# A change to a kernel

A Trainium2 kernel in raw Bass. Each change is traced through the code before it is run; then its result is given, and at the end why.

## The inputs

From the reference program:

~~~python
D_MODEL = 1024
BATCH = 1
SEQ = 512
DEPTH = 2
CTX_LEN = 256
GRID_W = 64
N_MIXERS = 4
GROUP_W = D_MODEL // N_MIXERS
D_MIX = GROUP_W * N_MIXERS
HEAD_DIM = 64
HG_DK = 64
HG_DV = 64
HG_HEADS = GROUP_W // HG_DV
HG_CHUNK = 64
GA_HEADS = GROUP_W // HEAD_DIM
GA_KV = GA_HEADS // 2
DF_V = 64
DF_QK = DF_V // 2
DF_HEADS = GROUP_W // DF_V
WN_HEADS = GROUP_W // HEAD_DIM
WN_KV = WN_HEADS // 2
WINDOW = 128
Q_BLOCK = 128
ROPE_THETA = 10000.0
LN_EPS = 1e-5
RMS_EPS = 1e-6
IN_WIDTHS = (
    HG_HEADS * HG_DK, HG_HEADS * HG_DV, HG_HEADS * HG_DK, HG_HEADS * HG_DK,
    GA_HEADS * HEAD_DIM, GA_KV * HEAD_DIM, GA_KV * HEAD_DIM,
    DF_HEADS * 2 * DF_QK, DF_HEADS * 2 * DF_QK, DF_HEADS * DF_V,
    WN_HEADS * HEAD_DIM, WN_KV * HEAD_DIM, WN_KV * HEAD_DIM,
    D_MIX,
)
IN_WIDTH = sum(IN_WIDTHS)
SPLIT_AT = tuple(int(v) for v in np.cumsum(IN_WIDTHS)[:-1])
DEPTH_2 = 1
MIX_W = D_MODEL // N_MIXERS
N_Q_HEADS = MIX_W // HEAD_DIM
N_KV_HEADS = 2
GMLP_GROUPS = 4
def setup_inputs(seed=0):
    out = dict(first_inputs(seed))
    for name, value in second_inputs(seed + 1).items():
        if name != "x":
            out[name + "_2"] = value
    return out
def setup_inputs(seed=0):
    import zlib
    import numpy as np
    out = dict(_drawn_inputs(seed))
    spreads = {}
    factors = {'ctx': 2.81,
     'b_ada': 4.551,
     'hg_lb_logits': 8.0,
     'hg_norm_g': 23.847,
     'ga_q_norm_g': 27.336,
     'ga_k_norm_g': 26.377,
     'df_lambda': 5.825,
     'df_subln_g': 35.593,
     'wn_sink': 64.0}
    for name, (base, spread) in spreads.items():
        noise = np.random.default_rng([zlib.crc32(name.encode()), seed]).standard_normal(out[name].shape)
        drawn = base * np.exp(spread * noise) if base else spread * noise
        out[name] = __import__('jax').numpy.asarray(drawn.astype(out[name].dtype))
    for name, factor in factors.items():
        out[name] = (out[name] * factor).astype(out[name].dtype)
    return out
~~~

## The kernel

This version passes the check below. Parts that the changes do not touch are left out, as marked.

~~~python
import math
from contextlib import ExitStack
import numpy as np
import concourse.bass as bass
from concourse import mybir
from concourse.alu_op_type import AluOpType as ALU
F32 = mybir.dt.float32
U8 = mybir.dt.uint8
I32 = mybir.dt.int32
F32R = mybir.dt.float32r
ACT = mybir.ActivationFunctionType
AX = mybir.AxisListType.X
P = 128
D = 1024
KT = D // P
SEQ, CTX = 512, 256
TOK = SEQ + CTX
LT, CT = SEQ // P, CTX // P
TT = LT + CT
DEPTH = 2
GRID_W = 64
# ... lines 22 to 58 left out
    def at(self, *name):
        assert name in self.value or not self.counted, name
        return self.sem, self.value.get(name, 1)
# ... lines 62 to 73 left out
    def at(self, *name):
        assert name in self.value or not self.counted, name
        return self.sem, self.value.get(name, 1)
# ... lines 77 to 97 left out
def alongside(main, n_main, filler, n_filler):
    done = 0
    for i, _ in enumerate(main):
        while done * n_main < (i + 1) * n_filler:
            if next(filler, None) is None:
# ... lines 103 to 106 left out
def run(stream):
    for _ in stream:
        pass
# ... lines 110 to 117 left out
def list_weights(ring, a):
# ... lines 119 to 129 left out
    for l in range(DEPTH):
# ... lines 131 to 141 left out
        rows(("g0", l), w, C_G, 512)
        rows(("g1", l), w, C_G + 512, 512)
# ... lines 144 to 158 left out
        for half in range(2):
# ... lines 160 to 173 left out
def build(nc, a, out):
    ctx = ExitStack()
    with ctx:
# ... lines 177 to 202 left out
        at = 0
# ... lines 204 to 208 left out
        R_HT, R_WORK, R_V, R_G, R_QK, R_RING, R_TMP = regions
# ... lines 210 to 230 left out
        def bank(b):
            return psum[:, b, :]
# ... lines 233 to 267 left out
        yt_hi = part(R_HT.start, KT * TOK).rearrange("p (k t) -> p k t", k=KT)
        yt_lo = parts(R_G.start, TT, D)
# ... lines 270 to 341 left out
        mm_done, turn_done = steps("products_by_pe"), steps("transposes_by_pe")
# ... lines 343 to 356 left out
        gate_act = steps("gate_rows_by_act")
        y_act, y_dve = steps("y_turned_by_act"), steps("y_turned_by_dve")
# ... lines 359 to 405 left out
        WIDTH = {"ai": 256, "b": 512, "c": 512, "cv": 256, "d": 512, "g0": 512, "g1": 512, "out0": 512, "out1": 512,
# ... lines 407 to 469 left out
        def head_before(l, k, i):
# ... lines 471 to 473 left out
            steps_ = attention_steps(l)
            k = [j for j in range(len(steps_)) if head_number(l, j) <= n][-1]
            kind, m, e = steps_[k]
# ... lines 477 to 494 left out
        def turn_banks(l):
            steps_, place = attention_steps(l), {}
            uses = [("q", 0)]
            for i in range(len(steps_) + 4):
                if i + 2 < len(steps_) and steps_[i + 2][2] == 0:
                    uses.append(("q", tile_number(l, i + 2)))
                if 0 <= i - 2 < len(steps_):
                    uses = uses + [("t", i - 2) + x for x in turns_of(l, i - 2)]
                if 0 <= i - 4 < len(steps_) and steps_[i - 4][2] == last_e(steps_[i - 4][0]):
# ... lines 504 to 552 left out
        def tensor_program(pe):
            free = {}
            def bank_free(b, steps_value):
                free[b] = steps_value
# ... lines 557 to 563 left out
            def keep_going(b, n):
                for _ in range(n):
                    pe.matmul(bank(b)[:, 0:P], ident[:], ident[:], start=True, stop=True)
# ... lines 567 to 570 left out
            def ada(parts_):
                for l, n in parts_:
# ... lines 573 to 581 left out
                    bank_free(0, [ada_act.at("row", l, n)])
# ... lines 583 to 585 left out
                    pe.wait_ge(*ada_act.at("row", l, n))
                    transposes(raw[n % 2], 4, b).then_inc(turn_done(("ada", l, n)), 1)
                    bank_free(b, [ada_dve.at("column", l, n)])
                    yield True
            def modulate(l, m, x_tile):
                if l == 0:
                    pe.wait_ge(*x_loads[m].at(m))
                for half in range(2):
# ... lines 594 to 596 left out
                    bank_free(b, [(h_dve if half and l == 0 else h_act).at("h", l, m)])
# ... lines 598 to 618 left out
            def scan_inputs(l, t):
                for name, s, t0, t1 in hg_tiles(l):
# ... lines 621 to 629 left out
                    bank_free(b, [scan_dve.at("q", l, t, s) if name == "q" else scan_act.at(name, l, t, s)])
            def scan(l, t):
                banks = scan_banks(l)
                def level_mm(level, keys, queries, evacuated):
                    for g in range(0, scan_groups(l), 2):
# ... lines 635 to 644 left out
                        for hh in range(2):
                            bank_free(banks["level", level, g + hh], [evacuated(g + hh)])
                def turn_rows_of(src, tiles, use, at_src=0):
# ... lines 648 to 652 left out
                    bank_free(b, [scan_act.at("rows", l, t, *use)])
                def make_states(use, sums):
# ... lines 655 to 657 left out
                    for i, terms in enumerate(sums):
                        for n, (row, s) in enumerate(terms):
                            mm = pe.matmul(bank(b)[:, i * P:(i + 1) * P], key_rows[:, row, :], v_a[:, s, t * P:(t + 1) * P], start=n == 0, stop=n == len(terms) - 1)
                    mm.then_inc(scan_mm(("state", l, t) + use), 1)
                    bank_free(b, [scan_act.at("state", l, t, *use)])
# ... lines 663 to 679 left out
                pe.wait_ge(*rows_act.at("row", "ai", l, TT - 1))
# ... lines 681 to 692 left out
                for j in range(last_q_of(l)):
# ... lines 694 to 700 left out
                    bank_free(b, [scan_act.at("o", l, t, j)])
                yield True
            def turn_keys(l, tag, m):
# ... lines 704 to 709 left out
                bank_free(b, [keys_act.at("k", tag, l, m)])
            def stream(l, t):
                tiles = stream_tiles(t)
                for p, (tag, m) in enumerate(tiles):
# ... lines 714 to 721 left out
                    bank_free(b, [rows_act.at("row", tag, l, m)])
# ... lines 723 to 729 left out
            def gate(l, n):
                tag = "g%d" % n
                for m in range(last_q_of(l)):
                    open_bank(0)
                    yield from product_pieces(tag, l, m, 0, h_t, m == last_q_of(l) - 1, m == 0)
                    bank_free(0, [gate_act.at("row", tag, l, m)])
# ... lines 736 to 739 left out
            def prepare(l, k, banks):
# ... lines 741 to 750 left out
                bank_free(b, [qt_act.at("q", l, n)])
            def scores(l, k):
# ... lines 753 to 774 left out
                for j in range(2):
                    bank_free(map_bank(l, k, j), [soft_act.at("p", l, k, j)])
            def turn_weights(l, k, which, banks):
                kind, m, e = attention_steps(l)[k]
                blocks = blocks_of(kind, m)
                for i, half in which:
# ... lines 781 to 787 left out
                    bank_free(b, [turn_read(l, k, i, half)])
            def sum_values(l, k):
# ... lines 790 to 798 left out
                    for half in range((len(blocks) + 2) // 3):
                        pe.wait_ge(*turn_read(l, k_, i, half))
                for x, (_, w, s) in enumerate(blocks):
                    for j, (k_, i, h) in enumerate(heads):
                        mm = pe.matmul(bank(b)[64 * j:64 * j + 64, u * P:(u + 1) * P], value(kind, s, h), head_turned(l, k_, i)[0:w, x * P:(x + 1) * P],
                                       start=x == 0, stop=x == len(blocks) - 1)
                mm.then_inc(att_mm(("v", l, k)), 1)
                if e == last_e(kind):
                    bank_free(b, [ot_act.at("o", l, tile_number(l, k))])
            def turn_heads(l, k, banks):
                n = tile_number(l, k)
                b = banks["o", n]
                open_bank(b)
                pe.wait_ge(*ot_act.at("o", l, n))
                transposes((heads_t_2 if l == 2 else heads_t)[:, n % 2, :], 2, b).then_inc(turn_done(("o", l, n)), 1)
                bank_free(b, [o_dve.at("o", l, n)])
            def attend(l):
                steps_, banks = attention_steps(l), turn_banks(l)
                prepare(l, 0, banks)
                for i in range(len(steps_) + 4):
                    if i + 2 < len(steps_) and steps_[i + 2][2] == 0:
                        prepare(l, i + 2, banks)
                    if l == 2 and i == 0:
                        open_bank(map_bank(l, 0, 0))
                        keep_going(map_bank(l, 0, 0), 4)
                    if i < len(steps_):
                        scores(l, i)
                    turns = turns_of(l, i - 2) if 0 <= i - 2 < len(steps_) else []
                    if turns:
                        turn_weights(l, i - 2, turns[0:2], banks)
                    if 0 <= i - 3 < len(steps_):
                        sum_values(l, i - 3)
                    if turns:
                        turn_weights(l, i - 2, turns[2:], banks)
                    if 0 <= i - 4 < len(steps_) and steps_[i - 4][2] == last_e(steps_[i - 4][0]):
                        turn_heads(l, i - 4, banks)
                    yield True
            def turn_y(l, m):
                for half in range(2):
# ... lines 838 to 845 stand in the diff
            def spread_gate(l, v):
                for half in range(2):
                    open_bank(2 + half)
                    pe.wait_ge(*bc_dve.at("diag", l, v, half))
                    pe.matmul(bank(2 + half), ones, diag[:, 4 * half:4 * half + 4, :].rearrange("p i n -> p (i n)"),
                              start=True, stop=True).then_inc(turn_done(("gate", l, v, half)), 1)
                    bank_free(2 + half, [bc_act.at("gate", l, v, half)])
            def out_tile(l, n, m, ks):
                last, tag, b = m == last_q_of(l) - 1, "out%d" % n, m % 4
                for k in ks:
                    hi, lo = out_parts(l, 4 * n + k // 2)
                    if m == 0 and k % 2 == 0:
                        pe.wait_ge(*lo_dve.at(out_key(l, 4 * n + k // 2)))
                    if n == 0 and k % 4 == 0:
                        pe.wait_ge(*y_dve.at("y", l, m, k // 4))
                    y_hi_, y_lo_ = yt_hi[:, k, m * P:(m + 1) * P], yt_lo[m][:, k * P:(k + 1) * P]
                    pe.matmul(bank(b), y_lo_, hi[:, k % 2, :], start=k == 0, stop=False)
                    pe.matmul(bank(b), y_hi_, lo[:, k % 2, :], start=False, stop=False)
                    mm = pe.matmul(bank(b), y_hi_, hi[:, k % 2, :], start=False, stop=k == KT - 1)
                    if last and k % 2:
                        mm.then_inc(mm_done(("weights", ring.number(tag, l, k // 2))), 1)
                    if not last and k == KT - 1:
# ... lines 868 to 879 stand in the diff
                    out_tile(l, 0, m, range(amid, KT))
                    bank_free(m % 4, [tail_dve.at("read", l, 0, m)])
                    if m < (2 if l < DEPTH - 1 else 1):
                        spread_gate(l, m)
                for m in range(last_q):
                    open_bank(m % 4)
                    out_tile(l, 1, m, range(KT))
                    bank_free(m % 4, [tail_dve.at("read", l, 1, m)])
                    if m >= 1 and l < DEPTH - 1:
                        pe.wait_ge(*tail_dve.at("z", l, m - 1))
                        modulate(l + 1, m - 1, z[:, m - 1, :])
            def layer(l):
                for t in range(2):
                    beside = stream(l, t)
                    for m in range(AHEAD):
                        if t == 0 and l == 0 and m + 2 < TT:
                            modulate(0, m + 2, stage_x[m + 2])
                        next(beside)
                        if t == 0 and l > 0 and m == 0:
                            pe.wait_ge(*tail_dve.at("z", l - 1, TT - 1))
                            modulate(l, TT - 1, z[:, TT - 1, :])
                    scan_inputs(l, t)
                    next(beside)
# ... lines 903 to 908 stand in the diff
                for m in range(LT):
                    for half in range(2):
                        b = turned_bank(which, m, half)
                        open_bank(b)
                        if half == 0:
                            keep_going(b, ((0, 14, 28, 4), (0, 13, 13, 4))[which][m])
                        pe.wait_ge(*rms_act.at("row", which, m))
                        transposes(raw[half], 4, b).then_inc(turn_done(("xn", which, m, half)), 1)
                        bank_free(b, [(rms_act, rms_dve)[half].at("xn", which, m)])
            def feature_mm(i, b):
                open_bank(b)
                pe.wait_ge(*lo_dve.at(("fm", i)))
                hi, lo = parts_2(("fm", i))
                if i == 2:
                    keep_going(b, 6)
                for k in range(KT):
                    if i == 2:
                        pe.wait_ge(*xlo_dve.at("x", k))
                    mm = product_3(bank(b)[:, 0:SEQ], hi[:, k, :], lo[:, k, :], x_hi[k], x_lo[k], k == 0, k == KT - 1)
                mm.then_inc(mm_done(("weights", ring.number("fm", i))), 1)
            def product_rows_2(tag, m):
                b, rows = m % 2, slice(m * P, (m + 1) * P)
                per = SLOT // WIDTH[tag]
                for k in range(KT):
                    key = (tag, 2, k // per)
                    if tag == "ng":
                        if m == 0 and k == 0:
                            pe.wait_ge(*ring.landed(*key))
                        w = ring.view(*key)[:, k, :]
                        pe.matmul(bank(b)[:, 0:P], x_lo[k][:, rows].bitcast(F32), w, start=k == 0, stop=False)
                        mm = pe.matmul(bank(b)[:, 0:P], x_hi[k][:, rows].bitcast(F32), w, start=False, stop=k == KT - 1)
                    else:
                        if m == 0 and k % per == 0:
                            pe.wait_ge(*lo_dve.at(key))
                        hi, lo = parts_2(key)
                        w_hi, w_lo = hi[:, k % per, :], lo[:, k % per, :]
                        dst = bank(b)[:, 0:WIDTH[tag]]
                        pe.matmul(dst, x_lo[k][:, rows], w_hi, start=k == 0, stop=False)
                        pe.matmul(dst, x_hi[k][:, rows], w_lo, start=False, stop=False)
# ... lines 948 to 952 left out
            def turn_rows(src, name, m):
                open_bank(4 + m % 2)
                transposes(src[:, m, :], 2, 4 + m % 2).then_inc(turn_done(("y2", name, m)), 1)
                bank_free(4 + m % 2, [yt_act.at("y2", name, m)])
            def later_2(due):
                p, what, m = due
                if what == "mix":
# ... lines 960 to 965 left out
                    bank_free(b, [row2_dve.at("mixed", m)])
# ... lines 967 to 969 left out
                elif what == "keys":
# ... lines 971 to 974 left out
                    bank_free(b, [keys_act.at("k2", m)])
                elif what == "conformer":
# ... lines 977 to 982 left out
                    bank_free(b, [row2_act.at("conformer", m)])
                elif what == "turn row":
                    pe.wait_ge(*row2_act.at("conformer silu", m))
                    turn_rows(y_row, "row", m)
            def compressed_2(p):
                if p == 3:
                    for i in range(2):
                        feature_mm(i, 6 + i)
                        bank_free(6 + i, [(fm_act, fm_dve)[i].at("read", i)])
                if p in (8, 12):
# ... lines 993 to 1002 left out
                    bank_free(b, [cmp_act.at("hidden", i)])
                if p in (9, 13):
# ... lines 1005 to 1010 left out
                    bank_free(b, [cmp_act.at("compressed", i)])
                if p == 11:
                    open_bank(2)
                    keep_going(2, 9)
                    pe.wait_ge(*cmp_dve.at("kc"))
                    pe.transpose(bank(2)[:, 0:N_CMP], kc_rows[0:N_CMP, :], ident[0:N_CMP, 0:N_CMP]).then_inc(turn_done(("kc",)), 1)
                    bank_free(2, [cmp_act.at("kc")])
            def rows_2():
                due = sorted(LATER_2)
                for p, (tag, m) in enumerate(ROWS2):
                    open_bank(m % 2)
                    product_rows_2(tag, m)
                    bank_free(m % 2, [row2_act.at("read", tag, m)])
# ... lines 1024 to 1029 left out
            def block_2_inputs():
# ... lines 1031 to 1033 left out
                bank_free(0, [rms_act.at("cols_b")])
                open_bank(1)
                pe.transpose(bank(1)[:, 0:32], rows_pe[0:32, :], ident[0:32, 0:32]).then_inc(turn_done(("cols_pe",)), 1)
                bank_free(1, [rms_act.at("cols_pe")])
# ... lines 1038 to 1040 left out
                bank_free(2, [rms_act.at("ws")])
                rms_turned(0)
                for n, i in enumerate(range(2, 12)):
                    feature_mm(i, n % 4)
                    bank_free(n % 4, [(fm_dve if i in (7, 9) else fm_act).at("read", i)])
                run(rows_2())
            def attend_2():
                run(attend(2))
# ... lines 1049 to 1055 left out
            def product_wide(keys, lhs_of, lhs_ready, done_by, name, together=1):
                def blocks_of_tile(m, numbers):
                    for n in numbers:
                        hi, lo = split_pair(keys[n])
                        l_hi, l_lo = lhs_of(n)
                        for half in range(2):
# ... lines 1062 to 1066 left out
                            if n == len(keys) - 1:
                                names = [(name, m, half)] + ([("read", keys[i]) for i in numbers] if (m, half) == (LT - 1, 1) else [])
                                mm.then_inc(mm_done(*names), 1)
                                bank_free(b, [done_by(m, half)])
                    return mm
                open_bank(0)
                keep_going(0, 8)
# ... lines 1074 to 1085 left out
            def mixing():
                for d in range(KT):
                    for n in range(4):
# ... lines 1089 to 1091 left out
                        if d == 0 and n == 0:
                            keep_going(b, 11)
# ... lines 1094 to 1097 left out
                        bank_free(b, [mix_act.at("sig", d, n)])
                    hi, lo = split_pair(("branch", d))
                    pe.wait_ge(*lo_dve.at(("branch", d)))
                    if d == 0:
                        open_bank(2)
                        keep_going(2, 9)
                        pe.wait_ge(*xlo_dve.at("y", KT - 1))
                    for n in range(4):
# ... lines 1106 to 1111 left out
                        bank_free(b, [mix_dve.at("product", d, n)])
                product_wide([("out2", k) for k in range(KT)], lambda k: (mixed_hi[k], mixed_lo[k]), lambda k: xlo_dve.at("mixed", k),
                             lambda m, half: add_dve.at("x", m, half), "out2", 2)
            def hidden_layer():
                rms_turned(1)
                for f in range(FT):
# ... lines 1118 to 1121 left out
                    if f == 0:
                        keep_going(b, 7)
# ... lines 1124 to 1128 left out
                    bank_free(b, [mlp_act.at("relu", f)])
# ... lines 1130 to 1132 left out
            bank_free(0, [setup_act.at("cols_a")])
            run(ada([(0, n) for n in range(4)]))
# ... lines 1135 to 1145 left out
        for m in range(LT):
# ... lines 1147 to 1151 left out
            LATER_2.append((2 * LT + 5 + m + m // 2, 0, "turn row", m))
            LATER_2.append((2 * LT + 4 + m + m // 2, 1, "keys", m))
        def scalar_program(act):
            def copy(dst, src):
                return act.activation(dst, src, ACT.Copy)
# ... lines 1157 to 1159 left out
            def ada(parts_):
                for p, (l, n) in enumerate(parts_):
# ... lines 1162 to 1166 left out
                    copy(raw[n % 2], bank(0)).then_inc(ada_act(("row", l, n)), 1)
# ... lines 1168 to 1256 left out
            def stream(l, t):
                tiles = stream_tiles(t)
                for p, (tag, m) in enumerate(tiles):
# ... lines 1260 to 1263 left out
                    if tag in ("ai", "cv"):
                        copy((v_a if tag == "ai" else v_c)[:, m, :], ps[:, 0:256]).then_inc(rows_act(("row", tag, l, m)), 1)
                    else:
# ... lines 1267 to 1276 left out
                        if tag != "c":
                            x.then_inc(rows_act(("raw", tag, l, m)), 1)
                            x = copy((v_b if tag == "b" else v_d)[:, m, :], ps[:, n:512])
                            x.then_inc(rows_act(("row", tag, l, m)), 1)
                        else:
                            x.then_inc(rows_act(("raw", tag, l, m), ("row", tag, l, m)), 1)
# ... lines 1283 to 1287 left out
            def gate(l, n):
                tag = "g%d" % n
                for m in range(last_q_of(l)):
# ... lines 1291 to 1293 left out
                    copy(gated[:, m, 512 * n:512 * n + 512], bank(0)).then_inc(gate_act(("row", tag, l, m)), 1)
# ... lines 1295 to 1310 left out
                col = stats[:, 8 * (k % 40):8 * (k % 40) + 8]
                if k >= 4:
                    act.wait_ge(*att_mm.at("t", l, k - 4, *turns_of(l, k - 4)[-1]))
                for j in range(2):
                    act.wait_ge(*soft_dve.at("max", l, k, j))
                    act.activation(weights_of(l, k)[:, j, lo:hi], score_map(l, k, j)[:, lo:hi], ACT.Exp, bias=col[:, j:j + 1], scale=1.0,
                                   accum_out=col[:, 2 + j:3 + j]).then_inc(soft_act(("p", l, k, j)), 1)
                if kind == "d":
                    for j, h in enumerate(heads_of(kind, e)):
                        x = act.activation(col[:, 6 + j:7 + j], sinks[:, h:h + 1], ACT.Exp, bias=col[:, j:j + 1])
                    x.then_inc(soft_act(("sink", l, k)), 1)
            def read_turned(l, k, which, banks):
                kind, m, e = attention_steps(l)[k]
                blocks = blocks_of(kind, m)
                for i, half in which:
                    n, w = len(blocks[3 * half:3 * half + 3]), blocks[3 * half][1]
                    act.wait_ge(*att_mm.at("t", l, k, i, half))
                    if head_before(l, k, i) is not None:
                        act.wait_ge(*att_mm.at("v", l, head_before(l, k, i)))
                    copy(head_turned(l, k, i)[0:w, 3 * half * P:(3 * half + n) * P], bank(banks["t", k, i, half])[0:w, 0:n * P]).then_inc(pt_act(("t", l, k, i, half)), 1)
            def read_heads(l, k):
                n = tile_number(l, k)
                act.wait_ge(*att_mm.at("v", l, k))
                if n >= 2:
                    act.wait_ge(*turn_done.at("o", l, n - 2))
                copy((heads_t_2 if l == 2 else heads_t)[:, n % 2, :], bank(sum_bank(l, k))[:, 0:256]).then_inc(ot_act(("o", l, n)), 1)
            def attend(l):
                steps_, banks = attention_steps(l), turn_banks(l)
                prepare(l, 0, banks)
                for i in range(len(steps_) + 4):
                    if i + 2 < len(steps_) and steps_[i + 2][2] == 0:
                        prepare(l, i + 2, banks)
                    turns = []
                    if 0 <= i - 2 < len(steps_):
                        turns = [x for x in turns_of(l, i - 2) if by_act(steps_[i - 2][0], *x)]
                        read_turned(l, i - 2, turns[0:1], banks)
                    if i < len(steps_):
                        exps(l, i)
                    if turns:
# ... lines 1350 to 1363 stand in the diff
                    act.wait_ge(*mm_done.at("weights", ring.number(*out_place_left(l, j))))
                copy(out_parts(l, j)[0], ring.view(*out_key(l, j))).then_inc(hi_act((out_key(l, j),)), 1)
            def spread_gate(l, v):
                for half in range(2):
                    act.wait_ge(*turn_done.at("gate", l, v, half))
# ... lines 1369 to 1384 stand in the diff
                        spread_gate(l, m)
                    if m < 2:
                        split_out(l, 4 + m)
                split_out(l, 6)
                split_out(l, 7)
                if l < DEPTH - 1:
                    for m in range(last_q):
                        modulate(l + 1, m)
            def layer(l):
                for t in range(2):
                    beside = stream(l, t)
                    for m in range(AHEAD):
                        if t == 0 and l == 0 and m + 2 < TT:
                            modulate(0, m + 2)
                        next(beside)
                    scan_inputs(l, t)
                    if t == 0:
                        act.wait_ge(*lam_dve.at("sums", l))
                        act.activation(lam[:, 2:4], lam[:, 0:2], ACT.Exp).then_inc(lam_act(("exp", l)), 1)
                    next(beside)
                    alongside(scan(l, t), 14, beside, beside_steps(l, t))
                    stage_end(1 + 3 * l + t)
                alongside(attend(l), len(attention_steps(l)) + 4, gate_and_ada(l), 4 * last_q_of(l) + (16 if l < DEPTH - 1 else 0))
                stage_end(3 + 3 * l)
                layer_end(l)
            def split_input_2(j):
                key = SPLIT_2[j]
                act.wait_ge(*ring.landed(*key))
                if block_before_2(j) is not None:
                    act.wait_ge(*mm_done.at("weights", ring.number(*block_before_2(j))))
                copy(parts_2(key)[0], ring.view(*key)).then_inc(hi_act((key,)), 1)
            def features():
                for n, i in enumerate(range(2, 12)):
                    c, ps = i % 2, bank(n % 4)[:, 0:SEQ]
                    act.wait_ge(*mm_done.at("weights", ring.number("fm", i)))
                    if i in (2, 4):
                        copy(z_pad[:, FM_C[i], CONV_K - 1:], ps).then_inc(fm_act(("read", i)), 1)
                    elif i in (3, 5):
                        if i == 5:
# ... lines 1424 to 1431 left out
            def later_2(due):
                p, what, m = due
                if what == "turn u" or what == "turn row":
                    name, pair = ("u", 0) if what == "turn u" else ("row", 2)
# ... lines 1436 to 1500 left out
            def normed_row(which, m):
# ... lines 1502 to 1504 left out
                act.activation(raw_row, z[:, m, :], ACT.Copy, scale=stats[:, ROOT + m:ROOT + m + 1]).then_inc(rms_act(("row", which, m)), 1)
# ... lines 1506 to 1519 left out
            def block_2_inputs():
# ... lines 1521 to 1544 left out
                run(rows_2())
            def attend_2():
                run(attend(2))
# ... lines 1548 to 1550 left out
            def split_weights(keys, n):
# ... lines 1552 to 1557 left out
                elif keys is SPLIT_MLP:
# ... lines 1559 to 1610 left out
            run(ada([(0, n) for n in range(4)]))
# ... lines 1612 to 1623 left out
        def vector_program(dve):
# ... lines 1625 to 1642 left out
            def rstd_column(v, scale, eps, r, tmp, job, *names):
# ... lines 1644 to 1649 left out
                for step in range(3):
# ... lines 1651 to 1653 left out
                    dve.scalar_tensor_tensor(r, tmp, 1.5, r, ALU.subtract, ALU.mult).then_inc(job(*(names if step == 2 else ())), 1)
# ... lines 1655 to 1838 left out
            def read_turned(l, k, which, banks):
                kind, m, e = attention_steps(l)[k]
                blocks = blocks_of(kind, m)
                for i, half in which:
                    n, w = len(blocks[3 * half:3 * half + 3]), blocks[3 * half][1]
                    dve.wait_ge(*att_mm.at("t", l, k, i, half))
                    if head_before(l, k, i) is not None:
# ... lines 1846 to 1862 left out
                if l < 2:
                    at_c = 256 * "bcd".index(kind)
                    dst = o_bcd[:, m, at_c:at_c + 256].rearrange("p (j u d) -> p u j d", j=2, u=2)
                    dve.tensor_tensor(dst, src, bc(by_place, 3, [P, 2, 2, HD]), ALU.mult).then_inc(o_dve(("o", l, n)), 1)
                    return
                branch = kind_number(kind)
                dve.tensor_tensor(rec, rec, gates[:, m, :].rearrange("p (h b) -> p b h", b=3)[:, branch, :], ALU.mult).then_inc(o_dve(), 1)
                dve.wait_ge(*o_dve.now())
                y = y_b[:, m, :].rearrange("p (j u d) -> p u j d", j=2, u=2)
                if branch == 0:
                    dve.tensor_tensor(y, src, bc(by_place, 3, [P, 2, 2, HD]), ALU.mult).then_inc(o_dve(("o", l, n)), 1)
                else:
                    part_ = t_cos[:, 0:256].rearrange("p (u j d) -> p u j d", u=2, j=2)
                    dve.tensor_tensor(part_, src, bc(by_place, 3, [P, 2, 2, HD]), ALU.mult).then_inc(o_dve(), 1)
                    dve.wait_ge(*o_dve.now())
                    dve.tensor_tensor(y, y, part_, ALU.add).then_inc(o_dve(("o", l, n)), 1)
            def head_norm(l, o, gain, scale, first):
                n_t = last_q_of(l)
                n = n_t * NH
                for m in range(n_t):
                    dve.wait_ge(*(first if m == 0 else norm_dve.now()))
                    dve.tensor_tensor(o_sq, o[:, m, :], o[:, m, :], ALU.mult).then_inc(norm_dve(), 1)
                    dve.wait_ge(*norm_dve.now())
                    dve.reduce_sum(stats_n[:, 0, m * NH:(m + 1) * NH], o_sq.rearrange("p (h d) -> p h d", d=HD), AX).then_inc(norm_dve(), 1)
                    yield True
                dve.wait_ge(*norm_dve.now())
                rstd(stats_n[:, 0, 0:n], 1.0 / HD, RMS_EPS, stats_n[:, 1, 0:n], stats_n[:, 2, 0:n], norm_dve)
                yield True
                for m in range(n_t):
                    o3 = o[:, m, :].rearrange("p (h d) -> p h d", d=HD)
                    dve.tensor_tensor(o3, o3, bc(stats_n[:, 1, m * NH:(m + 1) * NH], 2, [P, NH, HD]), ALU.mult).then_inc(norm_dve(), 1)
                    dve.wait_ge(*norm_dve.now())
                    dve.scalar_tensor_tensor(o3, o3, scale, bc(gain, 1, [P, NH, HD]), ALU.mult, ALU.mult).then_inc(norm_dve(), 1)
                    yield True
            def attend(l):
                steps_, banks = attention_steps(l), turn_banks(l)
                if l < 2:
                    dve.wait_ge(*lam_dve.at("lam", l))
                def chores():
                    last_q = last_q_of(l)
                    yield from head_norm(l, o_bcd[:, 0:last_q, 256:512], gain_df[:], 0.2 + 0.6 * math.exp(-0.3 * l), o_dve.at("o", l, last_q - 1))
                    yield from head_norm(l, o_a[:, 0:last_q, :], gain_hg[:], 1.0, norm_dve.now())
                todo = None
                for i in range(len(steps_) + 4):
                    if i < len(steps_):
                        row_max(l, i)
                    if 1 <= i <= len(steps_):
# ... lines 1910 to 1934 stand in the diff
                dve.tensor_tensor(lo, ring.view(*out_key(l, j)), hi.bitcast(F32), ALU.subtract).then_inc(lo_dve((out_key(l, j),)), 1)
            def root_of_row(which, m):
                dve.wait_ge(*rms_act.at("squares", which, m))
                rstd_column(stats[:, SQUARES + m:SQUARES + m + 1], 1.0 / D, RMS_EPS, stats[:, ROOT + m:ROOT + m + 1], stats[:, ROOT_TMP + m:ROOT_TMP + m + 1],
                            rms_dve, ("root", which, m))
            def turned_row(which, m):
                dve.wait_ge(*turn_done.at("xn", which, m, 1))
                if m == 0:
                    dve.wait_ge(*rms_act.at("cols_b"))
                at_gain = (N1, N2)[which]
                dve.tensor_tensor((xn_a, xn_t)[which][:, 4:8, m * P:(m + 1) * P], bank(turned_bank(which, m, 1)).rearrange("p (j n) -> p j n", n=P),
                                  bc(cols_b[:, at_gain + 4:at_gain + 8], 2, [P, 4, P]), ALU.mult).then_inc(rms_dve(("xn", which, m)), 1)
            def mask_mixing():
                dve.wait_ge(*block2_loaded.at("all"))
                for g in range(4):
                    x = dve.tensor_tensor(ws[:, g, :], ws[:, g, :], tri, ALU.mult)
                x.then_inc(rms_dve(("ws",)), 1)
            def spread_gate(l, v):
                for half in range(2):
                    if v:
                        dve.wait_ge(*turn_done.at("gate", l, v - 1, half))
                    for j in range(4):
                        x = dve.tensor_scalar(diag[:, 4 * half + j, :], ident[:], ada_t[:, l, 16 + 4 * half + j, v:v + 1], None, ALU.mult)
# ... lines 1958 to 1972 stand in the diff
                    for m in range(last_q):
                        zz = z[:, m, 512 * n:512 * n + 512]
                        st = stats[:, 20 * m:20 * m + 20]
                        dve.wait_ge(*product_ready("out%d" % n, l, m, last_q - 1))
                        if n == 0 and m in (0, LT):
                            dve.wait_ge(*bc_act.at("gate", l, m // LT, 1))
                        if n == 0 and m == 0:
                            dve.wait_ge(*residual.at("all", l))
                        dve.tensor_tensor(zz, bank(m % 4), gate_bc[:, 0 if m < LT else 1, 512 * n:512 * n + 512], ALU.mult).then_inc(tail_dve(("read", l, n, m)), 1)
                        dve.wait_ge(*tail_dve.now())
                        dve.scalar_tensor_tensor(zz, xs[:, m, 512 * n:512 * n + 512], ALPHA, zz, ALU.mult, ALU.add).then_inc(tail_dve(), 1)
                        dve.wait_ge(*tail_dve.now())
                        dve.bn_stats(st[:, 6 * n:6 * n + 6], zz).then_inc(tail_dve(), 1)
                        if n == 1:
                            dve.wait_ge(*tail_dve.now())
                            dve.bn_aggr(st[:, 12:14], st[:, 0:12]).then_inc(tail_dve(), 1)
                            dve.wait_ge(*tail_dve.now())
                            rstd_column(st[:, 13:14], 1.0, LN_EPS, st[:, 14:15], st[:, 15:16], tail_dve)
                            dve.scalar_tensor_tensor(z[:, m, :], z[:, m, :], st[:, 12:13], ln_g, ALU.subtract, ALU.mult).then_inc(tail_dve(), 1)
                            dve.wait_ge(*tail_dve.now())
                            dve.scalar_tensor_tensor(z[:, m, :], z[:, m, :], st[:, 14:15], ln_b, ALU.mult, ALU.add).then_inc(tail_dve(("z", l, m)), 1)
                            if l == DEPTH - 1 and m >= 2:
                                turned_row(0, m - 2)
# ... lines 1996 to 2002 stand in the diff
                            split_out(l, 6)
                            split_out(l, 7)
                            if l == DEPTH - 1:
                                mask_mixing()
            def layer(l):
                lam_init = 0.8 - 0.6 * math.exp(-0.3 * l)
                dve.wait_ge(*gains.at("all", l))
                dve.tensor_scalar(neg_sinks[:], sinks[:], -1.0, None, ALU.mult).then_inc(lam_dve(), 1)
                dve.tensor_tensor(lam_rows[:, 0::2, :], lam_rows[:, 0::2, :], lam_rows[:, 1::2, :], ALU.mult).then_inc(lam_dve(), 1)
                dve.wait_ge(*lam_dve.now())
                dve.reduce_sum(lam[:, 0:2], lam_rows[:, 0::2, :], AX).then_inc(lam_dve(("sums", l)), 1)
                for t in range(2):
                    beside = stream(l, t)
                    for m in range(AHEAD):
                        if t == 0 and l == 0 and m + 2 < TT:
                            modulate(0, m + 2)
                        next(beside)
                    scan_inputs(l, t)
                    next(beside)
                    alongside(scan(l, t), 14, beside, beside_steps(l, t))
                    if t == 0:
                        dve.wait_ge(*lam_act.at("exp", l))
                        dve.tensor_tensor(lam[:, 4:5], lam[:, 3:4], lam[:, 2:3], ALU.subtract).then_inc(lam_dve(), 1)
                        dve.wait_ge(*lam_dve.now())
                        dve.tensor_scalar(lam[:, 5:6], lam[:, 4:5], -lam_init, None, ALU.add).then_inc(lam_dve(("lam", l)), 1)
                    stage_end(1 + 3 * l + t)
                alongside(attend(l), len(attention_steps(l)) + 4, gate_and_ada(l), 4 * last_q_of(l) + (16 if l < DEPTH - 1 else 0))
                stage_end(3 + 3 * l)
                layer_end(l)
            def split_input_2(j):
                key = SPLIT_2[j]
                hi, lo = parts_2(key)
                dve.wait_ge(*hi_act.at(key))
                dve.tensor_tensor(lo, ring.view(*key), hi.bitcast(F32), ALU.subtract).then_inc(lo_dve((key,)), 1)
            def layer_norm_pair(x, gain, offset, st, name):
                job = row2_dve
                for t in range(2):
                    dve.bn_stats(st[:, t, 0:6], x[:, t, :]).then_inc(job(), 1)
# ... lines 2041 to 2045 left out
                for t in range(2):
                    dve.tensor_scalar(x[:, t, :], x[:, t, :], st[:, t, 6:7], st[:, t, 8:9], ALU.subtract, ALU.mult).then_inc(job(), 1)
# ... lines 2048 to 2077 left out
            def causal_conv(dst, src, taps, w_at, bias, name):
                first = cols_b[:, w_at:w_at + 1]
                if bias is None:
# ... lines 2081 to 2099 left out
            def features(taps):
                for n, i in enumerate(range(2, 12)):
# ... lines 2102 to 2112 left out
                    for _ in range(0 if i < 4 else 6):
                        next(taps)
# ... lines 2115 to 2182 left out
            def attend_2():
                run(attend(2))
            def split_weights(keys, n):
# ... lines 2186 to 2190 left out
                dve.tensor_tensor(lo, ring.view(*key), hi.bitcast(F32), ALU.subtract).then_inc(lo_dve((key,)), 1)
            def split_data(hi, lo, src, *name):
                dve.wait_ge(*xhi_act.at(*name))
                return dve.tensor_tensor(lo, src, hi.bitcast(F32), ALU.subtract).then_inc(xlo_dve(name), 1)
# ... lines 2195 to 2258 left out
            dve.tensor_tensor(sm[:, 1, :], lg[:, 0, :], sm[:, 0, :], ALU.subtract).then_inc(setup_dve(), 1)
            dve.tensor_tensor(sm[:, 2, :], lg[:, 1, :], sm[:, 0, :], ALU.subtract).then_inc(setup_dve(("shifted",)), 1)
# ... lines 2261 to 2269 left out
            run(ada([(0, n) for n in range(4)]))
# ... lines 2271 to 2281 left out
        def pool_program(pool):
# ... lines 2283 to 2323 left out
            def gate_y(l, m):
                pool.wait_ge(*gy_act.at("silu", l, m))
                pool.tensor_tensor(gated[:, m, 0:256], gated[:, m, 0:256], o_a[:, m, :], ALU.mult).then_inc(gy_pool(), 1)
                pool.tensor_tensor(gated[:, m, 256:D], gated[:, m, 256:D], o_bcd[:, m, :], ALU.mult).then_inc(gy_pool(("y", l, m)), 1)
            def layer(l):
# ... lines 2329 to 2345 left out
                for m in range(1, last_q_of(l)):
                    gate_y(l, m)
# ... lines 2348 to 2407 left out
def shape_constants():
# ... lines 2409 to 2417 left out
    row, col = (t // GRID_W).astype(f), (t % GRID_W).astype(f)
    for dim in (HD, DQ):
        axis = dim // 2
        inv = (f(10000.0) ** (-np.arange(0, axis, 2, dtype=f) / f(axis))).astype(f)
        ar, ac = row[:, None] * inv, col[:, None] * inv
# ... lines 2423 to 2447 left out
~~~

## The check

Each version is built for the chip and then run in the instruction-level simulator with its race detector on. The run must end, and the outputs must be finite and agree with the reference within bounds. A version can fail by a data race, a semaphore race, a deadlock, NaN or inf, wrong values, a read of memory that it has not written, or a refusal by the build. The simulator fills memory that was never written with NaN and refuses most reads of bytes that still belong to an earlier tile.

## Change 1, to the kernel above

~~~diff
--- before.py
+++ after.py
@@ -838,8 +838,6 @@
                     b = 4 + (2 * m + half) % 4
                     open_bank(b)
                     if half == 0:
-                        if m == 0:
-                            keep_going(b, 12)
                         pe.wait_ge(*(gy_pool if m else gy_dve).at("y", l, m))
                     transposes(gated[:, m, half * 512:half * 512 + 512], 4, b).then_inc(turn_done(("y", l, m, half)), 1)
                     bank_free(b, [y_dve.at("y", l, m, half)])
@@ -868,12 +866,13 @@
                         mm.then_inc(mm_done(("tile", tag, l, m)), 1)
             def layer_end(l):
                 last_q = last_q_of(l)
-                turn_y(l, 0)
+                for half in range(2):
+                    bank_free(4 + half, [y_dve.at("y", l, 0, half)])
                 for m in range(last_q):
                     amid = 4 if m == 0 else 2
                     open_bank(m % 4)
                     if m == 0:
-                        keep_going(m, 3)
+                        keep_going(m, 10)
                     out_tile(l, 0, m, range(amid))
                     if m + 1 < last_q:
                         turn_y(l, m + 1)
@@ -903,6 +902,7 @@
                     alongside(scan(l, t), 14, beside, beside_steps(l, t))
                     stage_end(1 + 3 * l + t)
                 alongside(attend(l), len(attention_steps(l)) + 4, gate_and_ada(l), 4 * last_q_of(l) + (16 if l < DEPTH - 1 else 0))
+                turn_y(l, 0)
                 stage_end(3 + 3 * l)
                 layer_end(l)
             def rms_turned(which):
@@ -1350,14 +1350,17 @@
                         read_turned(l, i - 2, turns[1:], banks)
                     if 0 <= i - 3 < len(steps_) and steps_[i - 3][2] == last_e(steps_[i - 3][0]):
                         read_heads(l, i - 3)
+                    if l < 2 and len(steps_) - 1 <= i < len(steps_) + 2:
+                        gate_y(l, i - len(steps_) + 1)
                     yield True
             def gate_y(l, m):
+                act.wait_ge(*gate_act.at("row", "g0", l, m))
+                act.wait_ge(*gate_act.at("row", "g1", l, m))
                 act.activation(gated[:, m, :], gated[:, m, :], ACT.Silu).then_inc(gy_act(("silu", l, m)), 1)
-            def turn_y(l, m):
-                for half in range(2):
-                    act.wait_ge(*turn_done.at("y", l, m, half))
-                    copy(yt_hi[:, 4 * half:4 * half + 4, m * P:(m + 1) * P],
-                         bank(4 + (2 * m + half) % 4).rearrange("p (j n) -> p j n", n=P)).then_inc(y_act(("y", l, m, half)), 1)
+            def turn_half(l, m, half):
+                act.wait_ge(*turn_done.at("y", l, m, half))
+                copy(yt_hi[:, 4 * half:4 * half + 4, m * P:(m + 1) * P],
+                     bank(4 + (2 * m + half) % 4).rearrange("p (j n) -> p j n", n=P)).then_inc(y_act(("y", l, m, half)), 1)
             def split_out(l, j):
                 act.wait_ge(*ring.landed(*out_key(l, j)))
                 if out_place_left(l, j) is not None:
@@ -1369,16 +1372,15 @@
                     copy(gate_bc[:, v, half * 512:half * 512 + 512], bank(2 + half)).then_inc(bc_act(("gate", l, v, half)), 1)
             def layer_end(l):
                 last_q = last_q_of(l)
-                gate_y(l, 0)
-                split_out(l, 0)
-                gate_y(l, 1)
-                turn_y(l, 0)
-                for j in range(1, 4):
-                    split_out(l, j)
-                gate_y(l, 2)
+                for half in range(2):
+                    turn_half(l, 0, half)
+                    split_out(l, half)
+                split_out(l, 2)
+                split_out(l, 3)
                 for m in range(last_q):
                     if m + 1 < last_q:
-                        turn_y(l, m + 1)
+                        turn_half(l, m + 1, 0)
+                        turn_half(l, m + 1, 1)
                     if m + 3 < last_q:
                         gate_y(l, m + 3)
                     if m < (2 if l < DEPTH - 1 else 1):
@@ -1910,25 +1912,26 @@
                         settle(l, i - 1)
                     if 0 <= i - 2 < len(steps_):
                         read_turned(l, i - 2, [x for x in turns_of(l, i - 2) if not by_act(steps_[i - 2][0], *x)], banks)
+                    if todo is not None and i == len(steps_) + 3:
+                        run(todo)
+                        gate_y(l, 0)
                     if 0 <= i - 4 < len(steps_) and steps_[i - 4][2] == last_e(steps_[i - 4][0]):
                         place_heads(l, i - 4, banks)
                         if steps_[i - 4][0] == "c" and steps_[i - 4][1] == last_q_of(l) - 1:
                             todo = chores()
                     if todo is not None:
                         next(todo, None)
+                        if i % 3 == 0:
+                            next(todo, None)
                     yield True
-                if todo is not None:
-                    run(todo)
             def gate_y(l, m):
                 dve.wait_ge(*gy_act.at("silu", l, m))
                 dve.tensor_tensor(gated[:, m, 0:256], gated[:, m, 0:256], o_a[:, m, :], ALU.mult).then_inc(gy_dve(), 1)
                 dve.tensor_tensor(gated[:, m, 256:D], gated[:, m, 256:D], o_bcd[:, m, :], ALU.mult).then_inc(gy_dve(("y", l, m)), 1)
-            def turn_y(l, m):
-                for half in range(2):
-                    at = (2 * m + half) % 4
-                    dve.wait_ge(*y_act.at("y", l, m, half))
-                    dve.tensor_tensor(yt_lo[m][:, half * 512:half * 512 + 512].rearrange("p (j n) -> p j n", n=P), bank(4 + at).rearrange("p (j n) -> p j n", n=P),
-                                      yt_hi[:, 4 * half:4 * half + 4, m * P:(m + 1) * P].bitcast(F32), ALU.subtract).then_inc(y_dve(("y", l, m, half)), 1)
+            def turn_half(l, m, half):
+                dve.wait_ge(*y_act.at("y", l, m, half))
+                dve.tensor_tensor(yt_lo[m][:, half * 512:half * 512 + 512].rearrange("p (j n) -> p j n", n=P), bank(4 + (2 * m + half) % 4).rearrange("p (j n) -> p j n", n=P),
+                                  yt_hi[:, 4 * half:4 * half + 4, m * P:(m + 1) * P].bitcast(F32), ALU.subtract).then_inc(y_dve(("y", l, m, half)), 1)
             def split_out(l, j):
                 hi, lo = out_parts(l, j)
                 dve.wait_ge(*hi_act.at(out_key(l, j)))
@@ -1958,15 +1961,15 @@
                     x.then_inc(bc_dve(("diag", l, v, half)), 1)
             def layer_end(l):
                 last_q = last_q_of(l)
-                gate_y(l, 0)
-                split_out(l, 0)
-                turn_y(l, 0)
-                split_out(l, 1)
+                for half in range(2):
+                    turn_half(l, 0, half)
+                    split_out(l, half)
                 split_out(l, 2)
                 split_out(l, 3)
                 dve.memset(ones, 1.0).then_inc(bc_dve(), 1)
                 spread_gate(l, 0)
-                turn_y(l, 1)
+                turn_half(l, 1, 0)
+                turn_half(l, 1, 1)
                 if l < DEPTH - 1:
                     spread_gate(l, 1)
                 for n in range(2):
@@ -1996,7 +1999,8 @@
                             if l == DEPTH - 1 and m >= 1:
                                 root_of_row(0, m - 1)
                         elif m + 2 < last_q:
-                            turn_y(l, m + 2)
+                            turn_half(l, m + 2, 0)
+                            turn_half(l, m + 2, 1)
                             if m < 2:
                                 split_out(l, 4 + m)
                         elif m == last_q - 1:
~~~

### Trace

1. The hunks in order.
   - PE `turn_y`: drops 12 warming products on bank 4.
   - PE `layer_end`: `turn_y(l, 0)` becomes two `bank_free(4 + half, …)` records. Warming on bank 0 goes from 3 to 10.
   - PE `layer`: `turn_y(l, 0)` now sits between `attend` and `stage_end`.
   - ACT `attend`: `gate_y` for rows 0, 1, 2, with new waits on `gate_act`. `turn_y` becomes `turn_half`.
   - ACT `layer_end`: order of `turn_half` and `split_out` changes.
   - DVE `attend`: at `i == len(steps_) + 3` runs the chores and `gate_y(l, 0)`, before `place_heads`. Chores get an extra pull when `i % 3 == 0`.
   - DVE `turn_half` and `layer_end`: same bytes (`yt_lo`, `yt_hi`, banks 4..7), new interleaving.

2. ACT's early Silu: does ACT wait on rows that it has not yet issued? `gate_y` waits `gate_act.at("row", "g0", l, m)` and the same for `"g1"`, and ACT itself increments both. Such a wait placed too early would never end. The step list is left out. The calls suggest two score maps per step: 4 steps per row for kind c and 2 for each other kind, so 8 per row. For l=1 that gives 32 steps, `n_main` 36, `n_filler` 16. Main step i runs before the filler of its own index.
   - At i=31 the filler has been pulled until `done * 36 >= 31 * 16 = 496`: 14 pulls.
   - Four pulls per row put g1 rows 0, 1, 2 at 4, 8, 12; g0 is copied earlier, in `stream`. Row 0 is ready.
   - i=32: 512/36 gives 15, row 1 needs 8.
   - i=33: 528/36 gives 15, row 2 needs 12.

3. The same for l=0, with 48 steps, `n_main` 52 and `n_filler` 40. At i=47, 1880/52 gives 37 pulls. Rows 0 to 2 of g1 need 4, 8, 12 with gates first, or 20, 24, 28 should the ada part come first. Both orders hold. The new self-waits are met, and they also order the copy into `gated` before the in-place Silu. The Trainium skill's VectorE page says that program order alone does not make a same-engine read after write safe, and reports a stale ScalarE accumulator read too.

4. Are rows gated once each? Rows 0, 1, 2 go in `attend`. `layer_end` keeps `if m + 3 < last_q: gate_y(l, m + 3)`: row 3 for l=1, rows 3, 4, 5 for l=0. `gy_act` names keep ascending order. The guard `l < 2` keeps `attend(2)` free of it.

5. DVE chores: are they finished before `gate_y(l, 0)` reads `o_a` and `o_bcd`? `run(todo)` directly precedes it. The last writer of `o_a[:, 0, :]` is the `scalar_tensor_tensor` of m=0 in `head_norm`. The m=1 trip then issues a product and does `dve.wait_ge(*norm_dve.now())`, which covers the m=0 increment. The kind-c part of `o_bcd[:, 0, :]` was normed earlier and is covered likewise. Extra pulls only hasten this chain: each link carries its own wait, and an exhausted `next(todo, None)` is harmless.

6. Are the other kinds of row 0 placed? The chore's first wait is `o_dve.at("o", l, last_q - 1)`, and it is used for c, so c holds tiles 0 to `last_q - 1` and comes first. Rows then ascend within each later kind. Row 0 of the last kind (l=1: steps 24, 25) is placed at i=29, while the gate comes at i=35. In between more `place_heads` calls run, whose waits in the l < 2 path are in omitted lines. The only placement after the gate is step 31, row 3, disjoint from row 0.

7. That moved order raises a question for Pool. Pool's `gate_y(l, m)` reads `o_bcd[:, m, :]` after waiting only `gy_act` silu; its opening waits are left out. `norm_dve` records no names in the chores, so a link through `gy_dve("y", l, 0)` is plausible. Such a link no longer implies the last placement, of row `last_q - 1`. Follow l=1, row 3.
   - Silu 3 is issued in ACT `layer_end` at m=0, after `turn_half(l, 1, 0)`, which waits `turn_done.at("y", 1, 1, 0)`.
   - PE issues that transpose after `out_tile(l, 0, 0, range(4))`, whose k=0 waits `y_dve.at("y", l, 0, 0)`.
   - DVE makes that increment in `layer_end`, behind the last `place_heads` on its strict FIFO queue.
   
   So the silu wait of row 3 brings the placement with it. For l=0 row 5 the chain is longer still. Rows 1 and 2 of the last kind are placed by i=31 and i=33 for l=1, before the gate at 35.

8. Rows 1 and 2 on Pool: did the old silu time carry an order that is now lost? The old silu 1 followed ACT's own attention, `stage_end(3 + 3 * l)` and `split_out(l, 0)`, while the new one comes before `stage_end`. Their order must come from Pool's omitted lines or from `stage_end`, whose body is also omitted. This stays the least visible point.

9. PE's early `turn_y(l, 0)`: banks 4 and 5. `open_bank(b)` uses the releases recorded in `attend`, so an attention reader of bank 4 or 5 is waited for. `transposes` then waits `gy_dve.at("y", l, 0)`. Can this cycle? DVE needs silu 0, which ACT issues at i=len-1 after gate rows that PE produced earlier. If the bank's release is the last `o_dve`, DVE emits it right after `gate_y(l, 0)` with no need of PE beyond `turn_heads`, already issued. No cycle.

10. Reuse of banks 4 and 5: next openings are `turn_y(l, 2)`, b = 4 + (4+half)%4 = 4, 5. `layer_end` records `bank_free(4 + half, [y_dve.at("y", l, 0, half)])`. ACT reads first and DVE only after `y_act`, so `y_dve` covers both readers and no two engines meet there, the collision the Trainium skill's PSUM page warns of. `turn_y(l, 1)` uses banks 6 and 7.

11. Removed waits: the old keep_going on bank 4 wrote only `[:, 0:P]`, carrying no dependency. The ten on bank 0 follow `open_bank(0)`, and `out_tile` starts with `start=k == 0`, overwriting them.

12. `layer_end` interleave. ACT: turn_half(0), split 0, turn_half(1), split 1, split 2, split 3. DVE has the same order. `y_act` 0 needs `turn_done` y 0, which PE issues before its first wait on `lo_dve`. DVE's `split_out` waits `hi_act`, issued by ACT in step. PE's `out_tile` for k 0..3 needs split 0, 1 and y half 0, all without PE products of that tile. `split_out(l, 0)` now comes later relative to attention, so its destination is no more exposed. `yt_hi` over `h_t` is written after `turn_done` y, which follows every gate product on PE.

13. Operands: every moved instruction keeps its engine and memory; Pool touches SBUF only.

14. Weighing: no fault found in printed lines. The riskiest new access is Pool's read of the last `o_bcd` row now that DVE's `gate_y(l, 0)` precedes the last `place_heads`. It is closed by `pe.wait_ge(*y_dve.at("y", l, m, k // 4))` ahead of `turn_y(l, 1)` and ACT's wait before silu 3. The remainder rests on Pool's omitted waits and `stage_end`. The forecast is a pass, with a data race the likeliest alternative.

Verdict before the run: it passes the check (chance of passing: 84 in 100).

### Result

The version passed the check.

## Why change 1 passed

A near version deadlocked:

~~~text
DeadlockException: Deadlock detected!
simulate(): machine quiescent with 16 timeline(s) still parked — deadlock:
  Core 0: DVE waits for ACT, ACT waits for DVE.
  Core 0: DVE is stuck at I-14862 (TensorTensor, kernel.py:1930): y_gated_by_act (Sem150) is 0 and must be >= 1. ACT I-11226 (Activation, kernel.py:1359) would add 1, but comes 8 i
~~~

From that version to this one:

~~~diff
--- before.py
+++ after.py
@@ -1905,6 +1905,4 @@
                     yield from head_norm(l, o_bcd[:, 0:last_q, 256:512], gain_df[:], 0.2 + 0.6 * math.exp(-0.3 * l), o_dve.at("o", l, last_q - 1))
                     yield from head_norm(l, o_a[:, 0:last_q, :], gain_hg[:], 1.0, norm_dve.now())
-                    gate_y(l, 0)
-                    yield True
                 todo = None
                 for i in range(len(steps_) + 4):
@@ -1917,4 +1915,5 @@
                     if todo is not None and i == len(steps_) + 3:
                         run(todo)
+                        gate_y(l, 0)
                     if 0 <= i - 4 < len(steps_) and steps_[i - 4][2] == last_e(steps_[i - 4][0]):
                         place_heads(l, i - 4, banks)
~~~

The place that breaks most easily is DVE's wait for `silu` inside attention, because ACT's Silu is itself queued behind DVE's maxima.

ACT issues `gate_y(l, 0)` at `i == len(steps_) - 1`. Before that, in the same trip, it runs `exps(l, i)`, which waits `soft_dve.at("max", l, k, j)` for the last step. DVE must therefore issue that trip's `row_max` before it waits for Silu 0.

In the near version the gate was the last chore. Take layer 0 with 48 steps, a count inferred from the calls. The last c tile is placed at i=27, and 26 chore yields precede the gate. One pull per trip plus one at each `i % 3 == 0` makes 26 pulls by i=45, so the gate is issued at i=46. DVE stops there, before `row_max(0, 47)`. ACT stops in `exps(0, 47)`, before its Silu.

The message names both engines and shows `y_gated_by_act` still 0, so this is the first Silu. ACT's parked wait is not printed and is likely that maximum.

The passing lines `if todo is not None and i == len(steps_) + 3:`, `run(todo)` and `gate_y(l, 0)` put the gate at i=51, after every maximum. The code's wait order decides the case, and the message confirms it.

The trace in hindsight. The forecast was right. Step 9 came closest to the deciding point: it placed Silu 0 at `i=len-1` and asked about a cycle, but for ACT it looked only at the gate rows that PE produces. It never followed ACT's `exps` wait on `soft_dve`, the edge that closed the near version's cycle. Step 5 quoted the placement of `run(todo)` and the gate, but used it only for data order and said that the extra pulls only hasten the chain. Step 8 is incomplete: it examines only the old Silu 1, while the old Silu 2 came after ACT's `turn_y(l, 0)` and so after DVE's gate of row 0, an order that the new Silu 2 no longer carries.

Steps 2 and 3 rest on an inferred step count and on unseen filler yields. Step 6 leaves open the waits in the left-out lines of `place_heads`, and steps 7 and 8 leave open Pool's left-out waits and `stage_end`. The passing run shows that none of these made a fault in the simulator, but it does not confirm the inferred counts. No run on a chip is shown.

To carry over. When a cross-engine wait moves into an interleaved loop, find the trip at which each engine issues its side, extra generator pulls included. Then check that the producer needs nothing the waiting engine issues only later.
